# A change to a kernel

A Trainium2 kernel in Tile for eight cores. Each change is traced through the code before it is run; then its result is given, and at the end why.

## The inputs

From the reference program:

~~~python
D_MODEL = 2048
BATCH = 1
SEQ = 256
DEPTH = 1
N_MEM = 256
EPS = 1e-5
D_MIX = D_MODEL
D_A = D_MIX // 2
D_B = D_MIX - D_A
CHUNK = 128
A_GROUPS = 8
A_GROUP_DIM = D_A // A_GROUPS
HEAD_DIM = 64
B_Q_HEADS = D_B // HEAD_DIM
B_KV_HEADS = 2
B_GROUP = B_Q_HEADS // B_KV_HEADS
WINDOW = 128
BLOCK = 128
X_HEADS = 4
X_HEAD_DIM = D_MODEL // X_HEADS
D_FF = 5632
IN_COLS = 2 * D_A + D_B + 2 * B_KV_HEADS * HEAD_DIM
NEG = -1e30
kernel_name = "hybrid_sgu_swa_sink_macaron_layer"
_drawn_inputs = setup_float32
def setup_float32(seed: int = 0) -> dict:
    key = jax.random.key(0)
    ks = jax.random.split(key, 32)
    L, D, F = DEPTH, D_MODEL, D_FF
    def nrm(k, shape, scale):
        return jax.random.normal(k, shape, dtype=jnp.float32) * scale
    def gain(k, shape):
        return 1.0 + 0.05 * jax.random.normal(k, shape, dtype=jnp.float32)
    return {
        "x": nrm(ks[0], (BATCH, SEQ, D), 1.0),
        "mem": nrm(ks[1], (BATCH, N_MEM, D), 1.0),
        "g_ffn1": gain(ks[2], (L, D)),
        "w1_gate": nrm(ks[3], (L, D, F), D ** -0.5),
        "w1_up": nrm(ks[4], (L, D, F), D ** -0.5),
        "w1_down": nrm(ks[5], (L, F, D), F ** -0.5),
        "g_mix": gain(ks[6], (L, D)),
        "w_in": nrm(ks[7], (L, D, IN_COLS), D ** -0.5),
        "g_v": gain(ks[8], (L, D_A)),
        "w_s": nrm(ks[9], (L, A_GROUPS, CHUNK, CHUNK), 0.5 * CHUNK ** -0.5),
        "b_s": 1.0 + 0.1 * jax.random.normal(ks[10], (L, A_GROUPS, CHUNK), dtype=jnp.float32),
        "sinks": nrm(ks[11], (L, B_Q_HEADS), 0.5),
        "g_a_out": gain(ks[12], (L, D_A)),
        "g_b_out": gain(ks[13], (L, D_B)),
        "w_out": nrm(ks[14], (L, D_MIX, D), D_MIX ** -0.5),
        "g_x": gain(ks[15], (L, D)),
        "g_mem": gain(ks[16], (L, D)),
        "w_xq": nrm(ks[17], (L, D, D), D ** -0.5),
        "w_xkv": nrm(ks[18], (L, D, 2 * D), D ** -0.5),
        "w_xo": nrm(ks[19], (L, D, D), D ** -0.5),
        "g_ffn2": gain(ks[20], (L, D)),
        "w2_gate": nrm(ks[21], (L, D, F), D ** -0.5),
        "w2_up": nrm(ks[22], (L, D, F), D ** -0.5),
        "w2_down": nrm(ks[23], (L, F, D), F ** -0.5),
        "g_final": gain(ks[24], (D,)),
    }
def setup_float32(seed=0):
    import zlib
    import numpy as np
    out = dict(_drawn_inputs(seed))
    spreads = {}
    factors = {'g_v': 7.448, 'sinks': 4.316, 'g_x': 8.0, 'g_mem': 8.0, 'g_ffn2': 3.952}
    for name, (base, spread) in spreads.items():
        noise = np.random.default_rng([zlib.crc32(name.encode()), seed]).standard_normal(out[name].shape)
        drawn = base * np.exp(spread * noise) if base else spread * noise
        out[name] = __import__('jax').numpy.asarray(drawn.astype(out[name].dtype))
    for name, factor in factors.items():
        out[name] = (out[name] * factor).astype(out[name].dtype)
    return out
def setup_inputs():
    return {k: jnp.asarray(v).astype(jnp.bfloat16) for k, v in setup_float32(0).items()}
~~~

## The kernel

This version passes the check below. Parts that the changes do not touch are left out, as marked.

~~~python
# ... lines 1 to 7 stand in the diff
C8 = ("core_a", "core_b", "hbm")
C4 = ("core_a", "core_b")
AF = mybir.ActivationFunctionType
ALU = mybir.AluOpType
AX = mybir.AxisListType
ET = mybir.EngineType
G = [list(range(8))]
EPS = 1e-5
# ... lines 16 to 22 stand in the diff
        "g_v": (None, C8), "g_a_out": (None, C8), "g_b_out": (None, C8), "g_final": (C8,),
        "w_s": (None, C8, None, None), "b_s": (None, C8, None), "sinks": (None, C8),
    }
def _tables():
    q = np.arange(128)[:, None]
    k = np.arange(128)[None, :]
# ... lines 29 to 40 stand in the diff
    def ps(self, shape, dt=F32, name="bank"):
        return self.pp.tile(shape, dt, tag="b", name=name)
    def wload(self, out, in_):
        d = self.nc.sync.dma_start(out=out, in_=in_)
        q = self.wq
        if len(q) >= self.depth:
            self.tc.add_manual_dep(
                d.ins, q[-self.depth].ins.name,
                mybir.DependencyInfo(mybir.DependencyClass.Sync, mybir.DependencyReason.DATA),
                reason="queue depth")
        q.append(d)
        return d
    def rs_col(self, ss, n, inv, name):
        nc = self.nc
        t = self.sm.tile([128, n], F32, name=name + "_t")
        nc.vector.tensor_scalar(out=t[:], in0=ss, scalar1=inv, scalar2=EPS, op0=ALU.mult, op1=ALU.add)
        r = self.sm.tile([128, n], F32, name=name)
        nc.gpsimd.tensor_tensor(out=r[:], in0=t[:], in1=self.nhalf[:, 0:n], op=ALU.pow)
        return r
    def diag(self, col, n, name):
        d = self.tmp.tile([128, n, 128], F32, tag="diag", name=name)
        for i in range(n):
            self.nc.vector.tensor_scalar(out=d[:, i], in0=self.identF, scalar1=col[:, i:i + 1], scalar2=None, op0=ALU.mult)
        return d
    def bcast(self, d, n, out):
        p = self.ps([128, n * 128])
        self.nc.tensor.matmul(p[:], self.onesF[:], d[:].rearrange("p a b -> p (a b)"), start=True, stop=True)
        self.nc.vector.tensor_copy(out, p[:])
    def send(self, out, in_, pat="R p f -> S p R f", rearrange=False):
        cc = self.cc
        s = cc.sems[self.nsem]
        self.nsem += 1
        kw = {"rearrange": pat} if rearrange else {"repeat": pat}
        inc = cc.remote_dma_broadcast_einops(out, in_, remote_sem=s, **kw)
        return (s, inc, out)
    def recv(self, tok):
        s, inc, out = tok
        self.cc.wait_inc(s, inc, acquire=[out])
    FT = (320, 448, 576, 0, 128, 256)
    def load_gu(self, w, gate, up):
# ... lines 81 to 94 left out
    def load_down(self, wd, wdt, w):
        v = w[0].rearrange("(r f) c -> f r c", r=8)
        for j in range(5):
            self.wload(wd[:, :, j, :], v[self.FT[j]:self.FT[j] + 128])
        self.wload(wdt[:], v[256:320])
    def act_piece(self, gate, up, rows, rsb, dst):
        nc, tmp = self.nc, self.tmp
        t = tmp.tile([128, 256], F32, tag="gt", name="gt")
        nc.vector.tensor_tensor(out=t[0:rows], in0=gate, in1=rsb[0:rows], op=ALU.mult)
        s = tmp.tile([128, 256], F32, tag="gs", name="gs")
        nc.scalar.activation(s[0:rows], t[0:rows], AF.Silu)
        u = tmp.tile([128, 256], F32, tag="gup", name="gup")
# ... lines 107 to 115 stand in the diff
            tail = self.ps([128, 256], name="gut") if c == 1 else None
            def mm(j, ki):
                k = korder[ki]
                st, sp = ki == 0, ki == 15
                for x in range(2):
                    f = self.gu_cols(3 * c + j, x)
                    nc.tensor.matmul(banks[j][:, x], w[:, k, f:f + 128], rhs(k), start=st and x == 0, stop=sp, skip_group_check=True)
# ... lines 123 to 125 left out
            for ki in range(split):
# ... lines 127 to 130 left out
                if c == 0 and ki == 3 and mid is not None:
                    mid()
            if rsb is None:
                rsb = rsb_fn()
            for j in range(njs):
                for ki in range(split, 16):
# ... lines 137 to 172 stand in the diff
        ss1a = [rb.tile([128, 8, 1], F32, name="ss1a%d" % i) for i in range(2)]
        ssva = [rb.tile([128, 8, 1], F32, name="ssva%d" % i) for i in range(2)]
        ssya = [rb.tile([128, 8, 2], F32, name="ssya%d" % i) for i in range(2)]
        ss2a = rb.tile([128, 8, 1], F32, name="ss2a")
# ... lines 177 to 192 stand in the diff
        wsn = sm.tile([128, 128], BF, name="wsn")
        nc.gpsimd.dma_start(out=wsn[:], in_=ins["w_s"][0, 0])
        bsb = sm.tile([128, 128], BF, name="bsb")
        nc.gpsimd.dma_start(out=bsb[:], in_=ins["b_s"][0].to_broadcast([128, 128]))
        gfb = sm.tile([128, 256], BF, name="gfb")
# ... lines 198 to 226 stand in the diff
        V.tensor_copy(gT[:, 0:16], gp[:])
        gmix, gx, gf2 = gT[:, 32:34], gT[:, 34:36], gT[:, 36:38]
        gv, ga, gb = gT[:, 38:39], gT[:, 39:40], gT[:, 40:41]
        def transposes(src, dst, goff, k0, on_act):
            p = self.ps([128, 4, 256], BF, name="tp")
            for kk in range(4):
                for h in range(2):
                    nc.tensor.transpose(p[:, kk, h * 128:(h + 1) * 128], src[:, h, (k0 + kk) * 128:(k0 + kk + 1) * 128], identB[:])
            if not on_act:
                V.tensor_tensor(out=dst[:, k0:k0 + 4], in0=p[:], in1=gT[:, goff + k0:goff + k0 + 4].unsqueeze(2).to_broadcast([128, 4, 256]), op=ALU.mult)
            else:
                for kk in range(4):
                    S.activation(dst[:, k0 + kk], p[:, kk], AF.Copy, scale=gT[:, goff + k0 + kk:goff + k0 + kk + 1])
        for k0 in range(0, 16, 4):
            transposes(xn, xT, 0, k0, (k0 // 4) % 2 == 1)
# ... lines 242 to 248 stand in the diff
            for h in range(2):
                j1 = sm.tile([128, 2048], BF, tag="hgx", name="j1")
                S.activation(j1[:], xn[:, h], AF.Square, accum_out=ssx[:, h:h + 1])
# ... lines 252 to 446 stand in the diff
                        r, j = 2 * hd + d // 2, d % 2
                        mm(p[:, mt], Vall[j][:, r, mt * 128:(mt + 1) * 128], wxo[:, 2 * r + j], start=d == 0, stop=d == 3)
                S.copy(VW[:, 2 * hd:2 * hd + 2], p[:])
            h2 = sm.tile([128, 2, 256], F32, tag="hA", name="h2")
            hgx = sm.tile([128, 8, 256], FP, tag="hgx", name="hgx")
# ... lines 452 to 464 stand in the diff
                self.bcast(dy, 2, ryb[:].rearrange("p a b -> p (a b)"))
                ua = tmp.tile([128, 2, 2, 128], F32, tag="sc", name="ua")
                for ab in range(2):
                    V.tensor_tensor(out=ua[:, ab], in0=wp[:, 2 * ab:2 * ab + 2], in1=ryb[:, ab].unsqueeze(1).to_broadcast([128, 2, 128]), op=ALU.mult)
                V.tensor_tensor(out=ua[:, 0], in0=ua[:, 0], in1=ua[:, 1], op=ALU.add)
                V.tensor_tensor(out=h2[:, :, sl], in0=ua[:, 0], in1=h1[:, :, sl], op=ALU.add)
                dst = hgx[:].rearrange("p (s two) f -> p s two f", two=2)[:, :, h]
                for j in range(2):
# ... lines 473 to 483 stand in the diff
            for m in range(4):
                for k in range(16):
                    mm(qp[:, m], wxq[:, k, m * 128:(m + 1) * 128], Hx[:, k // 2, (k % 2) * 128:(k % 2 + 1) * 128], start=k == 0, stop=k == 15)
            qT = sm.tile([128, 4, 128], FP, name="qT")
            V.tensor_copy(qT[:, 0:2], qp[:, 0:2])
            S.copy(qT[:, 2:4], qp[:, 2:4])
# ... lines 490 to 500 left out
            pe2 = tmp.tile([128, 256], F32, tag="sc", name="pe2")
# ... lines 502 to 515 left out
            h3 = sm.tile([128, 2, 256], F32, tag="hB", name="h3")
# ... lines 517 to 538 left out
            for m in range(2):
                self.recv(t3[m])
            rs3b = sm.tile([128, 256], F32, tag="rsb", name="rs3b")
            def mid3():
                self.recv(ts3)
                st["d3"] = self.diag(self.rs_sum(ss3a, 2, 2048, "r3"), 2, "d3")
            def rsb3():
# ... lines 546 to 552 stand in the diff
                if i % 8 == 0:
                    self.recv(toks[j])
                for h in range(2):
                    mm(dn[:, h], a[:, h * 128:(h + 1) * 128], w, start=i == 0 and h == 0, stop=False, skip_group_check=True)
            for j in range(3, 6):
                self.recv(toks[j])
# ... lines 559 to 574 left out
                ob = big.tile([128, 8, 256], BF, tag="t8a" if h == 0 else "t8b", name="ob")
                V.tensor_scalar(out=ob[:], in0=F[h][:, :, 0:256], scalar1=rf[:, 0:1], scalar2=None, op0=ALU.mult)
                (nc.sync if h == 0 else nc.scalar).dma_start(out=self.out[0, h * 128:(h + 1) * 128, :], in_=ob[:].rearrange("p a b -> p (a b)"))
    def scaled_send(self, h, g, sl, hg, dst):
        for j in range(2):
            self.nc.vector.tensor_scalar(out=hg[:, j * 128:(j + 1) * 128], in0=h[:, j, sl], scalar1=g[:, j:j + 1], scalar2=None, op0=ALU.mult)
        return self.send(dst, hg[:])
    def ss_col(self, h, sl, onesB):
        nc = self.nc
        sq = self.tmp.tile([128, 2, 128], BF, tag="sq", name="sq")
# ... lines 585 to 589 left out
    def ss_send(self, h, sl, onesB, dst):
        p = self.ss_col(h, sl, onesB)
        c = self.sm.tile([128, 1], F32, tag="ssc", bufs=2, name="ssc")
        self.nc.vector.tensor_copy(c[:], p[:])
        return self.send(dst[:], c[:])
    def rs_sum(self, ssall, n, width, name):
        s = self.sm.tile([128, n], F32, name=name + "_s")
        self.nc.vector.tensor_reduce(out=s[:], in_=ssall[:].rearrange("p r n -> p n r"), axis=AX.X, op=ALU.add)
        return self.rs_col(s[:], n, 1.0 / width, name)
# ... lines 599 to 603 left out
        k.acts = k.sm
        with tc.manual_schedule():
            k.build()
~~~

## The check

Each version is built for the chip and then run in the instruction-level simulator with its race detector on. The run must end, and the outputs must be finite and agree with the reference within bounds. A version can fail by a data race, a semaphore race, a deadlock, NaN or inf, wrong values, a read of memory that it has not written, or a refusal by the build. The simulator fills memory that was never written with NaN and refuses most reads of bytes that still belong to an earlier tile. Tile gives a tile its slot at its first write; tiles of one tag take their slots in the order in which the code first writes them, while other ready work may be reordered; a deadlock over slots is found when the kernel is built.

## Change 1, to the kernel above

~~~diff
--- before.py
+++ after.py
@@ -1,7 +1,9 @@
+import ml_dtypes
 import numpy as np
 import concourse.tile as tile
 import concourse.bass as bass
 from concourse import mybir
+from concourse.masks import make_identity
 BF = mybir.dt.bfloat16
 FP = mybir.dt.float16
 F32 = mybir.dt.float32
@@ -16,7 +18,7 @@
 NEG = -1e30
 def input_shard_spec():
     return {
-        "w1_gate": (None, None, C8), "w1_up": (None, None, C8), "w1_down": (None, None, C8),
+        "w1_gate": (None, None, C8), "w1_up": (None, None, C8), "w1_down": (None, C8, None),
         "w2_gate": (None, None, C8), "w2_up": (None, None, C8), "w2_down": (None, None, C8),
         "w_out": (None, None, C8), "w_xo": (None, None, C8), "w_xq": (None, None, C4),
         "g_mix": (None, C8), "g_x": (None, C8), "g_ffn2": (None, C8),
@@ -29,12 +31,7 @@
     prev = np.where(k > q, 0.0, NEG)
     own = np.where(k <= q, 0.0, NEG)
     tri = (k >= q).astype(np.float64)
-    t = np.concatenate([np.eye(128), prev, own, tri], axis=1).astype(np.float32)
-    sel = np.zeros((8, 128, 128), np.float32)
-    for c in range(8):
-        for j in range(128):
-            sel[c, (c // 4) * 64 + j % 64, j] = 1.0
-    return t, sel.reshape(1024, 128)
+    return np.concatenate([prev, own, tri], axis=1).astype(ml_dtypes.bfloat16)
 class K:
     def __init__(self, tc, ins, outs):
         self.tc, self.nc, self.ins, self.out = tc, tc.nc, ins, outs[0]
@@ -107,9 +104,8 @@
         upr = rsb[128 - rows:128]
         nc.vector.tensor_tensor(out=u[0:rows], in0=up, in1=upr, op=ALU.mult)
         nc.vector.tensor_tensor(out=dst, in0=s[0:rows], in1=u[0:rows], op=ALU.mult)
-    def gate_up(self, w, rhs, korder, rsb_fn, split, mid=None):
+    def gate_up(self, w, rhs, korder, rsb_fn, split, mid=None, done=None):
         nc = self.nc
-        toks = []
         rsb = None
         for c, njs in enumerate((3, 2)):
             banks = [self.ps([128, 2, 256], name="gu") for _ in range(njs)]
@@ -137,36 +133,41 @@
                     mm(j, ki)
                 a = self.acts.tile([128, 256], FP, tag="act%d" % (3 * c + j), name="act")
                 self.act_piece(banks[j][:, 0], banks[j][:, 1], 128, rsb, a[:])
-                toks.append(self.send(self.actall[3 * c + j][:], a[:]))
+                done(3 * c + j, a)
             if tail is not None:
                 for ki in range(split, 16):
                     mmt(ki)
                 a = self.acts.tile([64, 256], FP, tag="act5", name="act")
                 self.act_piece(tail[0:64], tail[64:128], 64, rsb, a[:])
-                toks.append(self.send(self.actall[5][:], a[:]))
-        return toks
+                done(5, a)
     def down_steps(self, wd, wdt):
         for j in range(5):
             for r in range(8):
                 yield j, self.actall[j][:, r], wd[:, r, j]
         for r in range(8):
             yield 5, self.actall[5][:, r], wdt[:, r]
+    def fill(self, ns):
+        while ns > 0 and self.fillers:
+            try:
+                ns -= next(self.fillers[0])
+            except StopIteration:
+                self.fillers.pop(0)
     def build(self):
         tc, nc, ins = self.tc, self.nc, self.ins
         pid = nc.sync.partition_id()
-        self.wq, self.depth, self.nsem = [], 4, 0
+        pidv = nc.vector.partition_id()
+        self.wq, self.depth, self.nsem = [], 3, 0
+        self.fillers = []
         self.gu_groups = [(0, 2), (2, 4), (4, 8), (8, 12), (12, 16)]
-        tabs, sels = _tables()
-        tab_d = nc.inline_tensor(tabs, name="ktab")
-        sel_d = nc.inline_tensor(sels, name="ksel")
+        tab_d = nc.inline_tensor(_tables(), name="ktab")
         big, sm, tmp, rb = self.big, self.sm, self.tmp, self.rb
         mm, V, S, P = nc.tensor.matmul, nc.vector, nc.scalar, nc.gpsimd
         W1 = big.tile([128, 16, 1408], BF, tag="gu", name="W1")
-        WD1 = big.tile([128, 8, 5, 256], BF, tag="wd", name="WD1")
-        WD1t = big.tile([64, 8, 256], BF, tag="wdt", name="WD1t")
+        WD1 = big.tile([128, 5, 2048], BF, tag="wd", name="WD1")
+        WD1t = big.tile([64, 2048], BF, tag="wdt", name="WD1t")
         xT = big.tile([128, 16, 256], FP, tag="t8a", name="xT")
         xn = big.tile([128, 2, 2048], BF, tag="t8b", name="xn")
-        win_t = big.tile([128, 16, 640], BF, tag="win", name="win_t")
+        win_t = big.tile([128, 16, 576], BF, tag="win", name="win_t")
         self.actall = [rb.tile([128 if j < 5 else 64, 8, 256], FP, name="actall%d" % j) for j in range(6)]
         H0 = [rb.tile([128, 8, 256], FP, name="H0%d" % i) for i in range(2)]
         H1 = [rb.tile([128, 8, 256], FP, name="H1%d" % i) for i in range(2)]
@@ -177,16 +178,31 @@
         ss3a = rb.tile([128, 8, 2], F32, name="ss3a")
         ssfa = [rb.tile([128, 8, 1], F32, name="ssfa%d" % i) for i in range(2)]
         shared = self.actall + H0 + H1 + ss1a + ssva + ssya + ssfa + [ss2a, ss3a]
-        F, Pall, Kall, Vall = H0, H0[1][:, :, 0:256], self.actall[0:2], self.actall[2:4]
+        F, Pall = H0, H0[1][:, :, 0:256]
+        Kall, Vall, parts = self.actall[2:4], self.actall[4:5] + H1[1:2], self.actall[0:2]
+        Vall = self.actall[0:2]
         gsA = sm.tile([16, 128], BF, name="gsA")
         gsB = sm.tile([25, 128], BF, name="gsB")
         x = ins["x"][0]
-        nc.sync.dma_start(out=gsA[:], in_=ins["g_ffn1"].rearrange("a (k p) -> (a k) p", p=128))
-        tabF = sm.tile([128, 512], F32, name="tabF")
-        nc.scalar.dma_start(out=tabF[:], in_=tab_d[:, :])
+        nc.gpsimd.dma_start(out=gsA[:], in_=ins["g_ffn1"].rearrange("a (k p) -> (a k) p", p=128))
         for c in range(2):
             nc.sync.dma_start(out=xn[:, 0, c * 1024:(c + 1) * 1024], in_=x[0:128, c * 1024:(c + 1) * 1024])
             nc.scalar.dma_start(out=xn[:, 1, c * 1024:(c + 1) * 1024], in_=x[128:256, c * 1024:(c + 1) * 1024])
+        identF = sm.tile([128, 128], F32, name="identF")
+        make_identity(nc, identF[:])
+        identF = identF[:]
+        self.identF = identF
+        identB = sm.tile([128, 128], BF, name="identB")
+        V.tensor_copy(identB[:], identF)
+        identH = sm.tile([128, 128], FP, name="identH")
+        V.tensor_copy(identH[:], identF)
+        self.onesF = sm.tile([128, 128], F32, name="onesF")
+        P.memset(self.onesF[:], 1.0)
+        onesB = sm.tile([128, 1], BF, name="onesB")
+        P.memset(onesB[:], 1.0)
+        self.nhalf = sm.tile([128, 4], F32, name="nhalf")
+        P.memset(self.nhalf[:], -0.5)
+        self.load_gu(W1, ins["w1_gate"], ins["w1_up"])
         nc.gpsimd.dma_start(out=gsB[0:16], in_=ins["g_mem"].rearrange("a (k p) -> (a k) p", p=128))
         for r, n, nm in ((16, 2, "g_mix"), (18, 2, "g_x"), (20, 2, "g_ffn2"), (22, 1, "g_v"), (23, 1, "g_a_out"), (24, 1, "g_b_out")):
             nc.gpsimd.dma_start(out=gsB[r:r + n], in_=ins[nm].rearrange("a (k p) -> (a k) p", p=128))
@@ -198,29 +214,15 @@
         nc.gpsimd.dma_start(out=gfb[:], in_=ins["g_final"][:].unsqueeze(0).to_broadcast([128, 256]))
         sinkb = sm.tile([128, 2], BF, name="sinkb")
         nc.gpsimd.dma_start(out=sinkb[:], in_=ins["sinks"][:, :].to_broadcast([128, 2]))
-        self.load_gu(W1, ins["w1_gate"], ins["w1_up"])
-        self.load_down(WD1, WD1t, ins["w1_down"])
-        selF = sm.tile([128, 128], F32, name="selF")
-        self.wload(selF[:], sel_d[bass.ds(pid * 128, 128), :])
+        tab = sm.tile([128, 384], BF, name="tab")
+        nc.gpsimd.dma_start(out=tab[:], in_=tab_d[:, :])
+        wdv = ins["w1_down"][0]
+        for j in range(5):
+            self.wload(WD1[:, j], wdv[self.FT[j]:self.FT[j] + 128])
+        self.wload(WD1t[:], wdv[256:320])
         xo = sm.tile([128, 2, 256], BF, name="xo")
         self.wload(xo[:], x.rearrange("(h p) f -> p h f", p=128)[:, :, bass.ds(pid * 256, 256)])
         win = ins["w_in"][0].rearrange("(k p) f -> p k f", p=128)
-        for a in range(0, 16, 8):
-            for i in range(3):
-                self.wload(win_t[:, a:a + 8, i * 128:(i + 1) * 128], win[:, a:a + 8, bass.ds(pid * 128 + 1024 * i, 128)])
-            self.wload(win_t[:, a:a + 8, 384:640], win[:, a:a + 8, 3072:3328])
-        identF, mask = tabF[:, 0:128], tabF[:, 128:384]
-        self.identF = identF
-        identB = sm.tile([128, 128], BF, name="identB")
-        V.tensor_copy(identB[:], identF)
-        identH = sm.tile([128, 128], FP, name="identH")
-        V.tensor_copy(identH[:], identF)
-        self.onesF = sm.tile([128, 128], F32, name="onesF")
-        P.memset(self.onesF[:], 1.0)
-        onesB = sm.tile([128, 1], BF, name="onesB")
-        P.memset(onesB[:], 1.0)
-        self.nhalf = sm.tile([128, 4], F32, name="nhalf")
-        P.memset(self.nhalf[:], -0.5)
         gT = sm.tile([128, 41], F32, name="gT")
         gp = self.ps([128, 16], BF)
         nc.tensor.transpose(gp[:], gsA[:], identB[0:16, 0:16])
@@ -242,7 +244,7 @@
         rs1b = sm.tile([128, 256], F32, tag="rsb", name="rs1b")
         h0 = sm.tile([128, 2, 256], F32, tag="hA", name="h0")
         wsT = sm.tile([128, 128], FP, name="wsT")
-        selB = sm.tile([128, 128], FP, name="selB")
+        maskS = sm.tile([128, 2, 257], BF, name="maskS")
         ssx = sm.tile([128, 2], F32, name="ssx")
         st = {}
         def mid1():
@@ -252,195 +254,277 @@
             st["d"] = self.diag(self.rs_col(ssx[:], 2, 1.0 / 2048, "rsx"), 2, "dx")
         def rsb1():
             self.bcast(st["d"], 2, rs1b[:])
+            return rs1b
+        with tc.collective(replica_groups=G, shared_outs=[t[:] for t in shared], sems=44) as cc:
+            self.cc = cc
+            acts = {}
+            self.gate_up(W1, lambda k: xT[:, k], list(range(16)), rsb1, 8, mid1, acts.__setitem__)
+            memn = big.tile([128, 2, 2048], BF, tag="t8b", name="memn")
+            memd = ins["mem"][0].rearrange("(h p) f -> p h f", p=128)
+            kvraw = W1[:, :, 1152:1408]
+            for a in range(0, 16, 8):
+                self.wload(kvraw[:, a:a + 8], win[:, a:a + 8, 3072:3328])
+            for h in range(2):
+                self.wload(memn[:, h], memd[:, h])
+            for dst, i in ((128, 1), (0, 0), (320, 2)):
+                for a in range(0, 16, 8):
+                    self.wload(win_t[:, a:a + 8, dst:dst + 128], win[:, a:a + 8, bass.ds(pid * 128 + 1024 * i, 128)])
+            wxkv = W1[:, :, 640:1152]
+            xkv = ins["w_xkv"][0].rearrange("(k p) f -> p k f", p=128)
+            for i in range(2):
+                for a in range(0, 16, 8):
+                    self.wload(wxkv[:, a:a + 8, i * 256:(i + 1) * 256], xkv[:, a:a + 8, bass.ds(pid * 256 + 2048 * i, 256)])
+            h1 = sm.tile([128, 2, 256], F32, tag="hB", name="h1")
+            hg1 = [sm.tile([128, 256], FP, tag="hg", bufs=4, name="hg") for _ in range(2)]
+            part = [sm.tile([128, 8, 256], FP, tag="hgx" if h else "part", name="part") for h in range(2)]
+            t1, ts1, tpart = {}, {}, {}
+            def dmm(banks, h, m, k):
+                w = WD1t[:, m * 128:(m + 1) * 128] if k == 5 else WD1[:, k, m * 128:(m + 1) * 128]
+                a = acts[k][0:64] if k == 5 else acts[k]
+                mm(banks[m // 4][:, m % 4], w, a[:, h * 128:(h + 1) * 128], start=k == 0 and m % 4 == 0, stop=k == 5, skip_group_check=True)
+            def dsum(h):
+                sl = slice(h * 128, (h + 1) * 128)
+                self.recv(tpart[h])
+                dn = self.ps([128, 2, 128], name="dn")
+                for r in range(8):
+                    mm(dn[:].rearrange("p a b -> p (a b)"), identH[:], parts[h][:, r], start=r == 0, stop=r == 7)
+                V.scalar_tensor_tensor(out=h1[:, :, sl], in0=dn[:], scalar=0.5, in1=h0[:, :, sl], op0=ALU.mult, op1=ALU.add)
+                t1[h] = self.scaled_send(h1, gmix, sl, hg1[h], H0[h][:, :, 0:256])
+                ts1[h] = self.ss_send(h1, sl, onesB, ss1a[h])
+            def down(h, hook=None):
+                banks = [self.ps([128, 4, 128], name="dp") for _ in range(4)]
+                for k in range(3):
+                    for m in range(16):
+                        dmm(banks, h, m, k)
+                for b in range(4):
+                    for k in range(3, 6):
+                        for m in range(4 * b, 4 * b + 4):
+                            dmm(banks, h, m, k)
+                    src = banks[b][:].rearrange("p a b -> p (a b)")
+                    dst = part[h][:, 2 * b:2 * b + 2].rearrange("p a b -> p (a b)")
+                    if b % 2 == 0:
+                        S.copy(dst, src)
+                    else:
+                        V.tensor_copy(dst, src)
+                    if hook is not None:
+                        hook(b)
+                tpart[h] = self.send(parts[h][:], part[h][:], "R p S f -> S p R f", True)
+            down(0)
+            xop = self.ps([128, 2, 256], BF)
+            for j in range(2):
+                for h in range(2):
+                    nc.tensor.transpose(xop[:, j, h * 128:(h + 1) * 128], xo[:, h, j * 128:(j + 1) * 128], identB[:])
+            S.copy(h0[:], xop[:])
             gp2 = self.ps([128, 25], BF)
             nc.tensor.transpose(gp2[:], gsB[:], identB[0:25, 0:25])
             V.tensor_copy(gT[:, 16:41], gp2[:])
             wp = self.ps([128, 128], BF)
             nc.tensor.transpose(wp[:], wsn[:], identB[:])
-            V.tensor_tensor(out=wsT[:], in0=wp[:], in1=tabF[:, 384:512], op=ALU.mult)
-            V.tensor_copy(selB[:], selF[:])
-            return rs1b
-        with tc.collective(replica_groups=G, shared_outs=[t[:] for t in shared], sems=40) as cc:
-            self.cc = cc
-            toks = self.gate_up(W1, lambda k: xT[:, k], list(range(16)), rsb1, 8, mid1)
-            memn = big.tile([128, 2, 2048], BF, tag="t8b", name="memn")
-            memd = ins["mem"][0].rearrange("(h p) f -> p h f", p=128)
-            for h in range(2):
-                self.wload(memn[:, h], memd[:, h])
-            wxkv = big.tile([128, 16, 512], BF, tag="gu", name="wxkv")
-            xkv = ins["w_xkv"][0].rearrange("(k p) f -> p k f", p=128)
-            for a in range(0, 16, 8):
-                for i in range(2):
-                    self.wload(wxkv[:, a:a + 8, i * 256:(i + 1) * 256], xkv[:, a:a + 8, bass.ds(pid * 256 + 2048 * i, 256)])
-            xop = self.ps([128, 2, 256], BF)
-            for j in range(2):
-                for h in range(2):
-                    nc.tensor.transpose(xop[:, j, h * 128:(h + 1) * 128], xo[:, h, j * 128:(j + 1) * 128], identB[:])
-            V.tensor_copy(h0[:], xop[:])
-            dn = self.ps([128, 2, 256], name="dn")
-            steps = list(self.down_steps(WD1, WD1t))
-            h1 = sm.tile([128, 2, 256], F32, tag="hB", name="h1")
-            hg1 = [sm.tile([128, 256], FP, tag="hg", bufs=4, name="hg") for _ in range(2)]
-            cut = 24
-            for i, (j, a, w) in enumerate(steps[:cut]):
-                if i % 8 == 0:
-                    self.recv(toks[j])
-                for m in range(2):
-                    mm(dn[:, m], w[:, m * 128:(m + 1) * 128], a, start=i == 0 and m == 0, stop=False, skip_group_check=True)
-            for j in range(3, 6):
-                self.recv(toks[j])
-            t1, ts1 = [], []
-            for h in range(2):
-                sl = slice(h * 128, (h + 1) * 128)
-                for i, (j, a, w) in enumerate(steps[cut:]):
-                    for m in range(2):
-                        mm(dn[:, m, sl], w[:, m * 128:(m + 1) * 128], a[:, sl], start=False, stop=i == 23, skip_group_check=True)
-                V.scalar_tensor_tensor(out=h1[:, :, sl], in0=dn[:, :, sl], scalar=0.5, in1=h0[:, :, sl], op0=ALU.mult, op1=ALU.add)
-                t1.append(self.scaled_send(h1, gmix, sl, hg1[h], H0[h][:, :, 0:256]))
-                ts1.append(self.ss_send(h1, sl, onesB, ss1a[h]))
+            V.tensor_tensor(out=wsT[:], in0=wp[:], in1=tab[:, 256:384], op=ALU.mult)
+            for g in range(2):
+                V.tensor_copy(maskS[:, g, 0:256], tab[:, 0:256])
+                V.tensor_scalar(out=maskS[:, g, 256:257], in0=sinkb[:, g:g + 1], scalar1=8.0, scalar2=None, op0=ALU.mult)
+            V.tensor_copy(win_t[:, :, 256:320], kvraw[:, :, bass.ds((pidv // 4) * 64 + 128, 64)])
+            for i in range(2):
+                V.tensor_copy(win_t[:, :, 448 + i * 64:512 + i * 64], kvraw[:, :, bass.ds((pidv // 4) * 64, 64)])
             memT = big.tile([128, 16, 256], FP, tag="t8a", name="memT")
             ssm = sm.tile([128, 2], F32, name="ssm")
             rsmb = sm.tile([128, 256], F32, name="rsmb")
             kvs = sm.tile([128, 4, 256], FP, name="kvs")
-            def mem_prep():
-                for k0 in range(0, 16, 4):
-                    transposes(memn, memT, 16, k0, (k0 // 4) % 2 == 1)
-                for h in range(2):
-                    j2 = sm.tile([128, 2048], BF, tag="hgx", name="j2")
-                    S.activation(j2[:], memn[:, h], AF.Square, accum_out=ssm[:, h:h + 1])
-                d = self.diag(self.rs_col(ssm[:], 2, 1.0 / 2048, "rsm"), 2, "dm")
-                self.bcast(d, 2, rsmb[:])
+            def hook1(b):
+                if b == 1:
+                    dsum(0)
+            down(1, hook1)
+            for k0 in range(0, 16, 4):
+                transposes(memn, memT, 16, k0, (k0 // 4) % 2 == 1)
+            for h in range(2):
+                j2 = sm.tile([128, 2048], BF, tag="hgx", name="j2")
+                S.activation(j2[:], memn[:, h], AF.Square, accum_out=ssm[:, h:h + 1])
+            rsm = self.rs_col(ssm[:], 2, 1.0 / 2048, "rsm")
+            zsb = [sm.tile([128, 3, 128], FP, name="zsb%d" % h) for h in range(2)]
+            vs = [sm.tile([128, 64], FP, name="vs%d" % h) for h in range(2)]
+            gu_ = [sm.tile([128, 128], FP, name="gu%d" % h) for h in range(2)]
+            gvn = [sm.tile([128, 128], F32, name="gvn%d" % h) for h in range(2)]
+            yg = [sm.tile([128, 2, 128], FP, tag="hg", bufs=4, name="yg") for _ in range(2)]
+            D = [dict(), dict()]
+            def win_v(h):
+                self.recv(t1[h])
+                zv = D[h]["zv"] = self.ps([128, 192], name="zv")
+                for k in range(16):
+                    mm(zv[:], H0[h][:, k // 2, (k % 2) * 128:(k % 2 + 1) * 128], win_t[:, k, 128:320], start=k == 0, stop=k == 15)
+            def win_z(h, i):
+                if i == 0:
+                    D[h]["z"] = self.ps([128, 3, 128], name="z")
+                c = (0, 320, 448)[i]
+                for k in range(16):
+                    mm(D[h]["z"][:, i], win_t[:, k, c:c + 128], H0[h][:, k // 2, (k % 2) * 128:(k % 2 + 1) * 128], start=k == 0, stop=k == 15)
+            def rs1(h):
+                self.recv(ts1[h])
+                r = D[h]["r1"] = self.rs_sum(ss1a[h], 1, 2048, "r1%d" % h)
+                D[h]["d1"] = self.diag(r, 1, "d1")
+            def rs1bc(h):
+                r1b = D[h]["r1b"] = sm.tile([128, 128], F32, name="r1b%d" % h)
+                self.bcast(D[h]["d1"], 1, r1b[:])
+            def evac_v(h):
+                zv, r1 = D[h]["zv"], D[h]["r1"]
+                S.activation(gvn[h][:], zv[:, 0:128], AF.Gelu, scale=r1[:, 0:1])
+                sqv = tmp.tile([128, 128], BF, tag="sqv", name="sqv")
+                ssv = sm.tile([128, 1], F32, name="ssv%d" % h)
+                S.activation(sqv[:], gvn[h][:], AF.Square, accum_out=ssv[:])
+                D[h]["tsv"] = self.send(ssva[h][:], ssv[:])
+                V.tensor_scalar(out=vs[h][:], in0=zv[:, 128:192], scalar1=r1[:, 0:1], scalar2=None, op0=ALU.mult)
+            def evac_u(h):
+                V.tensor_tensor(out=zsb[h][:, 0], in0=D[h]["z"][:, 0], in1=D[h]["r1b"][:], op=ALU.mult)
+                S.activation(gu_[h][:], zsb[h][:, 0], AF.Gelu)
+            def evac_qk(h):
+                V.tensor_tensor(out=zsb[h][:, 1:3], in0=D[h]["z"][:, 1:3], in1=D[h]["r1b"][:].unsqueeze(1).to_broadcast([128, 2, 128]), op=ALU.mult)
+            def mask_mm(h):
+                o = 0 if h else 128
+                D[h]["sp"] = [self.ps([128, 257], name="sp") for _ in range(2)]
+                for g in range(2):
+                    mm(D[h]["sp"][g][:, 0:257 - o], identB[:], maskS[:, g, o:257], start=True, stop=False, skip_group_check=True)
+            def scores(h):
+                for g in range(2):
+                    o = slice(g * 64, g * 64 + 64)
+                    for b in range(h + 1):
+                        mm(D[h]["sp"][g][:, b * 128:(b + 1) * 128], zsb[h][o, 1], zsb[b][o, 2], start=False, stop=b == h, skip_group_check=True)
+            def softmax(h):
+                n = 128 * (h + 1)
+                sp = D[h]["sp"]
+                mx = sm.tile([128, 2], F32, name="mx%d" % h)
+                den = sm.tile([128, 2], F32, name="den%d" % h)
+                pr = tmp.tile([128, 2, 257], F32, tag="pr", bufs=2, name="pr")
+                pn = tmp.tile([128, 2, 256], FP, tag="pn", bufs=2, name="pn")
+                for g in range(2):
+                    V.tensor_reduce(out=mx[:, g:g + 1], in_=sp[g][:, 0:n + 1], axis=AX.X, op=ALU.max)
+                V.tensor_scalar(out=mx[:], in0=mx[:], scalar1=-0.125, scalar2=None, op0=ALU.mult)
+                for g in range(2):
+                    S.activation(pr[:, g, 0:n + 1], sp[g][:, 0:n + 1], AF.Exp, scale=0.125, bias=mx[:, g:g + 1], accum_out=den[:, g:g + 1])
+                V.reciprocal(den[:], den[:])
+                for g in range(2):
+                    V.tensor_scalar(out=pn[:, g, 0:n], in0=pr[:, g, 0:n], scalar1=den[:, g:g + 1], scalar2=None, op0=ALU.mult)
+                D[h]["pn"] = pn
+            def ptrans(h):
+                nb = h + 1
+                pt = self.ps([128, 4, 128], FP, name="pt")
+                for g in range(2):
+                    for b in range(nb):
+                        nc.tensor.transpose(pt[:, g * nb + b], D[h]["pn"][:, g, b * 128:(b + 1) * 128], identH[:])
+                pT = D[h]["pT"] = tmp.tile([128, 4, 128], FP, tag="pT", bufs=2, name="pT")
+                V.tensor_copy(pT[:, 0:2 * nb], pt[:, 0:2 * nb])
+            def av(h):
+                nb = h + 1
+                op = self.ps([128, 128], name="op")
+                for g in range(2):
+                    for b in range(nb):
+                        mm(op[g * 64:(g + 1) * 64], vs[b][:], D[h]["pT"][:, g * nb + b], start=b == 0, stop=b == h)
+                V.tensor_scalar(out=yg[h][:, 1], in0=op[:], scalar1=gb, scalar2=None, op0=ALU.mult)
+                sq = D[h]["sq"] = tmp.tile([128, 2, 128], BF, tag="sqy", bufs=2, name="sqy")
+                S.activation(sq[:, 1], op[:], AF.Square)
+            def gate1(h):
+                self.recv(D[h]["tsv"])
+                rv = self.rs_sum(ssva[h], 1, 1024, "rv%d" % h)
+                vn = D[h]["vn"] = tmp.tile([128, 128], FP, tag="vn", bufs=2, name="vn")
+                V.tensor_scalar(out=vn[:], in0=gvn[h][:], scalar1=rv[:, 0:1], scalar2=None, op0=ALU.mult)
+            def gate2(h):
+                yp = self.ps([128, 128], name="yp")
+                mm(yp[:], D[h]["vn"][:], wsT[:], start=True, stop=True)
+                sv = tmp.tile([128, 128], F32, tag="sv", name="sv")
+                V.scalar_tensor_tensor(out=sv[:], in0=yp[:], scalar=gv, in1=bsb[:], op0=ALU.mult, op1=ALU.add)
+                V.scalar_tensor_tensor(out=yg[h][:, 0], in0=sv[:], scalar=ga, in1=gu_[h][:], op0=ALU.mult, op1=ALU.mult)
+                ya = D[h]["ya"] = tmp.tile([128, 128], F32, tag="ya", bufs=2, name="ya")
+                V.tensor_tensor(out=ya[:], in0=sv[:], in1=gu_[h][:], op=ALU.mult)
+            def ysend(h):
+                D[h]["ty"] = self.send(H1[h][:], yg[h][:].rearrange("p a b -> p (a b)"))
+                sq = D[h]["sq"]
+                S.activation(sq[:, 0], D[h]["ya"][:], AF.Square)
+            def ssy(h):
+                sp = self.ps([128, 2], name="ssyp")
+                for i in range(2):
+                    mm(sp[:, i:i + 1], D[h]["sq"][:, i], onesB[:], start=True, stop=True)
+                t = sm.tile([128, 2], F32, name="ssy%d" % h)
+                V.tensor_copy(t[:], sp[:])
+                D[h]["tsy"] = self.send(ssya[h][:], t[:])
+            tK, tV = {}, {}
             def kv(i):
                 p = self.ps([128, 256], name="kvp")
                 for k in range(16):
                     mm(p[:], wxkv[:, k, i * 128:(i + 1) * 128], memT[:, k], start=k == 0, stop=k == 15)
+                    yield 131
                 V.tensor_tensor(out=kvs[:, i], in0=p[:], in1=rsmb[:], op=ALU.mult)
-            mem_prep()
-            zsb = [sm.tile([128, 4, 128], FP, tag="zsb", bufs=2, name="zsb") for _ in range(2)]
-            kd = [sm.tile([128, 128], FP, name="kd%d" % h) for h in range(2)]
-            vs = [sm.tile([128, 64], FP, name="vs%d" % h) for h in range(2)]
-            gu_ = [sm.tile([128, 128], FP, name="gu%d" % h) for h in range(2)]
-            gvn = [sm.tile([128, 128], F32, name="gvn%d" % h) for h in range(2)]
-            tsv = []
-            for h in range(2):
-                self.recv(t1[h])
-                z = self.ps([128, 4, 128], name="z")
-                zv = self.ps([128, 128], name="zv")
-                for k in range(16):
-                    mm(zv[:], H0[h][:, k // 2, (k % 2) * 128:(k % 2 + 1) * 128], win_t[:, k, 128:256], start=k == 0, stop=k == 15)
-                ws_ = [0, 256, 384, 512]
-                for i in range(4):
-                    for k in range(16):
-                        mm(z[:, i], win_t[:, k, ws_[i]:ws_[i] + 128], H0[h][:, k // 2, (k % 2) * 128:(k % 2 + 1) * 128], start=k == 0, stop=k == 15)
-                self.recv(ts1[h])
-                r1 = self.rs_sum(ss1a[h], 1, 2048, "r1%d" % h)
-                d1 = self.diag(r1, 1, "d1")
-                r1b = tmp.tile([128, 128], F32, tag="r1b", name="r1b")
-                self.bcast(d1, 1, r1b[:])
-                S.activation(gvn[h][:], zv[:], AF.Gelu, scale=r1[:, 0:1])
-                sqv = tmp.tile([128, 128], BF, tag="sqv", name="sqv")
-                ssv = sm.tile([128, 1], F32, name="ssv%d" % h)
-                S.activation(sqv[:], gvn[h][:], AF.Square, accum_out=ssv[:])
-                tsv.append(self.send(ssva[h][:], ssv[:]))
-                V.tensor_tensor(out=zsb[h][:], in0=z[:], in1=r1b[:].unsqueeze(1).to_broadcast([128, 4, 128]), op=ALU.mult)
-                S.activation(gu_[h][:], zsb[h][:, 0], AF.Gelu)
-                kp = self.ps([128, 192], name="kp")
-                mm(kp[:, 0:128], selB[:], zsb[h][:, 2], start=True, stop=True)
-                mm(kp[:, 128:192], zsb[h][:, 3], selB[:, 0:64], start=True, stop=True)
-                V.tensor_copy(kd[h][:], kp[:, 0:128])
-                V.tensor_copy(vs[h][:], kp[:, 128:192])
-            kv(0)
-            kv(1)
-            tK = [self.send(Kall[i][:], kvs[:, i]) for i in range(2)]
-            wo2 = big.tile([128, 32, 256], BF, tag="win", name="wo2")
-            wout, wxo = wo2[:, 0:16], wo2[:, 16:32]
+                if i < 2:
+                    tK[i] = self.send(Kall[i][:], kvs[:, i])
+                else:
+                    tV[i - 2] = self.send(Vall[i - 2][:], kvs[:, i])
+            win_v(0)
+            dsum(1)
+            rs1(0)
+            win_z(0, 0)
+            rs1bc(0)
+            evac_v(0)
+            win_z(0, 1)
+            win_z(0, 2)
+            evac_u(0)
+            evac_qk(0)
+            win_v(1)
+            rs1(1)
+            mask_mm(0)
+            scores(0)
+            win_z(1, 0)
+            rs1bc(1)
+            evac_v(1)
+            evac_u(1)
+            softmax(0)
+            win_z(1, 1)
+            win_z(1, 2)
+            evac_qk(1)
+            gate1(0)
+            ptrans(0)
+            gate2(0)
+            mask_mm(1)
+            scores(1)
+            softmax(1)
+            av(0)
+            ysend(0)
+            gate1(1)
+            self.bcast(self.diag(rsm, 2, "dm"), 2, rsmb[:])
+            self.fillers = [kv(i) for i in range(4)]
+            self.fill(500)
+            ssy(0)
+            self.fill(1000)
+            gate2(1)
+            ptrans(1)
+            self.fill(500)
+            av(1)
+            ysend(1)
+            self.fill(500)
+            ssy(1)
+            self.fill(4300)
+            wout = big.tile([128, 16, 256], BF, tag="t8b", name="wout")
+            wxo = W1[:, :, 1152:1408]
             for dst, nm in ((wout, "w_out"), (wxo, "w_xo")):
                 for a in range(0, 16, 8):
                     self.wload(dst[:, a:a + 8], ins[nm][0].rearrange("(k p) f -> p k f", p=128)[:, a:a + 8])
-            wxq = big.tile([128, 16, 512], BF, tag="wd", name="wxq")
-            ty, tsy = [], []
-            yg = [sm.tile([128, 2, 128], FP, tag="hg", bufs=4, name="yg") for _ in range(2)]
-            for h in range(2):
-                nk = 128 * (h + 1)
-                sp = [self.ps([128, 256], name="sp") for _ in range(2)]
-                for g in range(2):
-                    o = slice(g * 64, g * 64 + 64)
-                    for b in range(h + 1):
-                        mm(sp[g][:, b * 128:(b + 1) * 128], zsb[h][o, 1], kd[b][o], start=True, stop=True)
-                mk = mask if h == 1 else mask[:, 128:256]
-                sc = tmp.tile([128, 2, 256], F32, tag="sc", name="sc")
-                for g in range(2):
-                    V.scalar_tensor_tensor(out=sc[:, g, 0:nk], in0=sp[g][:, 0:nk], scalar=0.125, in1=mk, op0=ALU.mult, op1=ALU.add)
-                mx = sm.tile([128, 2], F32, name="mx%d" % h)
-                V.tensor_reduce(out=mx[:], in_=sc[:, :, 0:nk], axis=AX.X, op=ALU.max)
-                V.tensor_tensor(out=mx[:], in0=mx[:], in1=sinkb[:], op=ALU.max)
-                ng = sm.tile([128, 2], F32, name="ng%d" % h)
-                V.tensor_scalar(out=ng[:], in0=mx[:], scalar1=-1.0, scalar2=None, op0=ALU.mult)
-                es = sm.tile([128, 2], F32, name="es%d" % h)
-                den = sm.tile([128, 2], F32, name="den%d" % h)
-                pr = tmp.tile([128, 2, 256], FP, tag="pr", name="pr")
-                for g in range(2):
-                    S.activation(pr[:, g, 0:nk], sc[:, g, 0:nk], AF.Exp, bias=ng[:, g:g + 1], accum_out=den[:, g:g + 1])
-                    S.activation(es[:, g:g + 1], sinkb[:, g:g + 1], AF.Exp, bias=ng[:, g:g + 1])
-                V.tensor_tensor(out=den[:], in0=den[:], in1=es[:], op=ALU.add)
-                V.reciprocal(den[:], den[:])
-                pt = self.ps([128, 4, 128], FP, name="pt")
-                for g in range(2):
-                    for b in range(h + 1):
-                        nc.tensor.transpose(pt[:, g * 2 + b], pr[:, g, b * 128:(b + 1) * 128], identH[:])
-                pT = tmp.tile([128, 4, 128], FP, tag="pT", name="pT")
-                for g in range(2):
-                    V.tensor_copy(pT[:, 2 * g:2 * g + h + 1], pt[:, 2 * g:2 * g + h + 1])
-                op = self.ps([128, 2, 64], name="op")
-                for g in range(2):
-                    for b in range(h + 1):
-                        mm(op[:, g], pT[:, 2 * g + b], vs[b][:], start=b == 0, stop=b == h)
-                on = tmp.tile([128, 2, 64], FP, tag="on", name="on")
-                for g in range(2):
-                    V.tensor_scalar(out=on[:, g], in0=op[:, g], scalar1=den[:, g:g + 1], scalar2=None, op0=ALU.mult)
-                ssy = sm.tile([128, 2], F32, name="ssy%d" % h)
-                sqo = tmp.tile([128, 128], BF, tag="sqv", name="sqo")
-                S.activation(sqo[:], on[:].rearrange("p a b -> p (a b)"), AF.Square, accum_out=ssy[:, 1:2])
-                self.recv(tsv[h])
-                rv = self.rs_sum(ssva[h], 1, 1024, "rv%d" % h)
-                vn = tmp.tile([128, 128], FP, tag="vn", name="vn")
-                V.tensor_scalar(out=vn[:], in0=gvn[h][:], scalar1=rv[:, 0:1], scalar2=None, op0=ALU.mult)
-                yp = self.ps([128, 256], name="yp")
-                mm(yp[:, 0:128], vn[:], wsT[:], start=True, stop=True)
-                ybp = self.ps([128, 128], FP, name="ybp")
-                nc.tensor.transpose(ybp[:], on[:].rearrange("p a b -> p (a b)"), identH[:])
-                sv = tmp.tile([128, 128], F32, tag="sv", name="sv")
-                V.scalar_tensor_tensor(out=sv[:], in0=yp[:, 0:128], scalar=gv, in1=bsb[:], op0=ALU.mult, op1=ALU.add)
-                ya = tmp.tile([128, 128], F32, tag="ya", name="ya")
-                V.tensor_tensor(out=ya[:], in0=sv[:], in1=gu_[h][:], op=ALU.mult)
-                V.tensor_scalar(out=yg[h][:, 0], in0=ya[:], scalar1=ga, scalar2=None, op0=ALU.mult)
-                V.tensor_scalar(out=yg[h][:, 1], in0=ybp[:], scalar1=gb, scalar2=None, op0=ALU.mult)
-                ty.append(self.send(H1[h][:], yg[h][:].rearrange("p a b -> p (a b)")))
-                sqa = tmp.tile([128, 128], BF, tag="sqv", name="sqa")
-                S.activation(sqa[:], ya[:], AF.Square)
-                mm(yp[:, 128:129], sqa[:], onesB[:], start=True, stop=True)
-                V.tensor_copy(ssy[:, 0:1], yp[:, 128:129])
-                tsy.append(self.send(ssya[h][:], ssy[:]))
-            kv(2)
-            kv(3)
-            tV = [self.send(Vall[i][:], kvs[:, 2 + i]) for i in range(2)]
+            wxq = big.tile([128, 16, 512], BF, tag="win", name="wxq")
             wxqv = ins["w_xq"][0].rearrange("(k p) f -> p k f", p=128)
             for a in range(0, 16, 4):
                 self.wload(wxq[:, a:a + 4], wxqv[:, a:a + 4])
+            W2 = W1
+            w2g, w2u = [ins[n][0].rearrange("(k p) f -> p k f", p=128) for n in ("w2_gate", "w2_up")]
+            gr = [(0, 4), (4, 8), (8, 12), (12, 16)]
+            for a, b in gr:
+                self.wload(W2[:, a:b, 256:576], w2g[:, a:b, 0:320])
+                self.wload(W2[:, a:b, 0:256], w2u[:, a:b, 0:256])
             Kown = sm.tile([128, 2, 2, 256], FP, name="Kown")
             for i in range(2):
                 self.recv(tK[i])
                 nc.sync.dma_start(out=Kown[:, :, i], in_=Kall[i][:, bass.ds((pid // 2) * 2, 2), :])
-            W2 = big.tile([128, 16, 1408], BF, tag="gu", name="W2")
-            self.gu_groups = [(0, 4), (4, 8), (8, 12), (12, 16)]
-            self.load_gu(W2, ins["w2_gate"], ins["w2_up"])
-            WD2 = big.tile([128, 8, 5, 256], BF, tag="wd", name="WD2")
-            WD2t = big.tile([64, 8, 256], BF, tag="wdt", name="WD2t")
-            self.load_down(WD2, WD2t, ins["w2_down"])
-            for i in range(2):
-                self.recv(tV[i])
-            VW = big.tile([128, 8, 256], FP, tag="t8b", name="VW")
+            VW = big.tile([128, 8, 256], BF, tag="t8a", name="VW")
             def vw(hd):
+                if hd == 0:
+                    self.fill(1e9)
+                    for i in range(2):
+                        self.recv(tV[i])
                 p = self.ps([128, 2, 256], name="vwp")
                 for mt in range(2):
                     for d in range(4):
@@ -452,13 +536,13 @@
             ss2c = sm.tile([128, 8, 1], F32, name="ss2c")
             for h in range(2):
                 sl = slice(h * 128, (h + 1) * 128)
-                self.recv(ty[h])
+                self.recv(D[h]["ty"])
                 wp = self.ps([128, 4, 128], name="wp")
                 for ab in range(2):
                     for m in range(2):
                         for r in range(8):
                             mm(wp[:, 2 * ab + m], wout[:, ab * 8 + r, m * 128:(m + 1) * 128], H1[h][:, r, ab * 128:(ab + 1) * 128], start=r == 0, stop=r == 7)
-                self.recv(tsy[h])
+                self.recv(D[h]["tsy"])
                 ry = self.rs_sum(ssya[h], 2, 1024, "ry%d" % h)
                 dy = self.diag(ry, 2, "dy")
                 ryb = tmp.tile([128, 2, 128], F32, tag="ryb", name="ryb")
@@ -473,11 +557,18 @@
                     V.tensor_scalar(out=dst[:, :, j * 128:(j + 1) * 128], in0=h2[:, j, sl].unsqueeze(1).to_broadcast([128, 4, 128]), scalar1=gx[:, j:j + 1], scalar2=None, op0=ALU.mult)
                 c = self.ss_col(h2, sl, onesB)
                 V.tensor_copy(ss2c[:].rearrange("p (s two) f -> p s two f", two=2)[:, :, h, 0], c[:, 0:1].to_broadcast([128, 4]))
-                vw(2 * h)
+                if h == 0:
+                    self.fill(4200)
             tq = self.send(H0[0][:, :, 0:256], hgx[:], "R p S f -> S p R f", True)
             ts2 = self.send(ss2a[:], ss2c[:], "R p S f -> S p R f", True)
-            vw(1)
-            vw(3)
+            for hd in range(4):
+                vw(hd)
+            for a, b in gr:
+                self.wload(W2[:, a:b, 1024:1408], w2g[:, a:b, 320:704])
+                self.wload(W2[:, a:b, 576:1024], w2u[:, a:b, 256:704])
+            WD2 = big.tile([128, 8, 5, 256], BF, tag="wd", name="WD2")
+            WD2t = big.tile([64, 8, 256], BF, tag="wdt", name="WD2t")
+            self.load_down(WD2, WD2t, ins["w2_down"])
             self.recv(tq)
             Hx = H0[0]
             qp = self.ps([128, 4, 128], name="qp")
@@ -546,7 +637,11 @@
                 self.bcast(st["d3"], 2, rs3b[:])
                 return rs3b
             ko = [2 * r for r in range(8)] + [2 * r + 1 for r in range(8)]
-            toks = self.gate_up(W2, lambda k: H1[k % 2][:, k // 2], ko, rsb3, 8, mid3)
+            toks = {}
+            def act_send(j, a):
+                toks[j] = self.send(self.actall[j][:], a[:])
+            self.gate_up(W2, lambda k: H1[k % 2][:, k // 2], ko, rsb3, 8, mid3, act_send)
+            cut = 24
             steps = list(self.down_steps(WD2, WD2t))
             dn = self.ps([128, 2, 256], name="dn")
             for i, (j, a, w) in enumerate(steps[:cut]):
~~~

### Trace

1. Hunks in order.
 - Imports; `w1_down` is now sharded on rows; the tables shrink to bf16 prev/own/tri.
 - `gate_up` hands each activation to `done`; `fill` drains generators.
 - WD1 becomes [128,5,2048], WD1t [64,2048], win_t 576 wide. `Vall` ends as `actall[0:2]`, the same as `parts`.
 - The identity is built on chip; `load_gu` moves earlier; win loads move later; sel and tabF go.
 - `sems=44`. FFN1 down becomes local partials, sent to `parts` and summed by identity matmuls.
 - The mixer is split into stages; mask and sink go in through PSUM; V and K columns are picked by `pidv`.
 - kv become generators; wout, wxo, wxq, W2 and VW take new places (t8b, W1 columns, win, t8a).
 - `vw` moves after the `tq` send; FFN2 uses `act_send`.

2. FFN1 shapes. A core's `w1_down` is [704,2048]. FT starts 320, 448, 576, 0, 128 take 128 rows each, and `wdv[256:320]` takes 64; 576+128=704, so every row is loaded once. `dmm` pairs acts[k] with WD1[:,k]. Its output m lands in bank m//4, column block m%4. Each bank is 4*128*4=2048 bytes. `start` is set only at k=0, m%4==0: m=0 clears the bank's bits, m=1..3 overwrite, and k=1..5 add. The Trainium skill's PSUM page supports one clear per bank with disjoint columns after it. The last trip, k=5, uses 64 rows on both sides.

3. Does each partial reach the right core? part[h][:,2b:2b+2] holds m=4b..4b+3, so slot S holds m=2S, 2S+1, which are features 256S..256S+255. The send `"R p S f -> S p R f"` puts R's piece at parts[h][:,R]. `dsum` adds eight pieces into 256 columns, (2,128), matching h1[:,:,sl]. h0 is copied and gT[:,16:41] is filled after down(0), before hook1 at b=1 of down(1). That order stands.

4. PSUM slots and slot order. down(1) holds four banks, and hook1 adds dn and one ss bank. In the mixer the peak is near five: zv, two sp, z, a bcast bank. A paused kv holds one more. hgx goes j1, j1, part[1], j2, j2, hgx; first writes come in that order, and j2 needs only the part[1] send, which waits for nothing later. diag goes d1(0), bcast, d1(1), bcast, dm: each is consumed before the next write.

5. Can a remote V write land in `parts` while another core still sums them? `Vall = self.actall[0:2]` is exactly that memory. Core X sends kvs after `kv(2)` matmuls. On X's PE these follow win_v(0) and win_v(1), whose reads of H0 are behind `self.recv(t1[h])`, the full count from all cores. Core Y sends t1[h] from hg1, made from h1, which reads dn after Y's matmuls on parts[h]. So every core's reads of both parts precede any V write. Matmuls start and complete in program order, per the Trainium skill's TensorE page, so the chain holds.

6. Later reuse of the same buffers. FFN2 activations go to actall[0..5] after t3 from all cores; h3 needs VW and the attention that reads Kown, hence Vall and Kall were read. tq writes H0[0] after recv of ty[0] and ty[1]; Y's ty[0] follows win_z(0,*), its last reads of H0[0]. H1 first receives yg. No overlap found.

7. Semaphores: FFN1 loses six activation sends and gains two tpart; the sequence otherwise keeps its sends. Demand falls by four while the allotment rises to 44. Each send takes its own index.

8. win_t coverage: columns 0:128 u, 128:256 v, 256:320 V head, 320:448 q, 448:512 and 512:576 K twice. All 576 are written. kvraw is w_in 3072:3328: K at (pid//4)*64, V 128 further. Two q heads per core and eight per KV head give pid//4. With K doubled, `zsb[h][o,1]` and `zsb[b][o,2]` share partitions o, for g=0 and g=1.

9. Mask through PSUM. h=0: o=128, sp[:,0:129] gets own and sink*8; n+1=129. h=1: 257 columns, prev, own, sink. Scores add with start=False onto bits the mask matmul set in the same columns. A bank takes 512 fp32. Zero times -1e30 stays finite; Exp with scale 0.125 and bias -0.125*max gives 0 there, and the sink column enters `accum_out`. Could the 64-row scores collide with the 128-row mask in one bank? g=0 and g=1 have separate banks, and the skill's measured collision is between different row tiles of one tiling mode; a full-array matmul shares rows with the 64-row tile. This closes less firmly than the rest.

10. `av` writes op[0:64] and op[64:128]: disjoint quadrants, so the second `start` leaves the first half alone. op is [feature, token], gb is per feature, and sq[:,i] against onesB yields token columns. ssy's two groups each finish in one matmul, so the second clear loses no data. gate1, gate2, av, ysend run in dependency order for both h.

11. Generators: one kv is 16*131=2096. Fills of 500, 1000, 500, 500, 4300 take 4+8+4+4+33=53 steps, so kv 0, 1 and 2 have sent, and tK[0], tK[1] exist before `self.recv(tK[i])`. The fill(4200) at h=0 finishes the last 11, so tV[1] exists before `vw(0)` receives it.

12. W1 reuse. kvraw and wxo take 1152:1408, wxkv 640:1152, early W2 0:576. Early W2 misses wxkv, which kv(3) still reads. The late loads, 576:1024 and 1024:1408, follow all `vw`. Tail chunk 256:320: gate at 512:576, up at 576:640, contiguous as tail[0:64], tail[64:128] want. `gu_cols` is left out, so the other offsets rest on that agreement. VW replaces memT in t8a only after fill(1e9); wout replaces memn after its transposes and squares; wxq replaces win_t after win_z(1,2).

13. Space: part adds 4096, pr about 3088, pn 2048, pT and sqy 1024 each; win returns 2048, tabF, sel and kd more. Net is several KiB. The pools' bufs are left out, so no total forms. GpSimd gets no PSUM operand; the VectorE instructions reading PSUM take one such tensor each. The use of VW as BF is in left-out lines; FP beside BF operands already appears with WD and acts.

14. Forecast: no printed fault found. The riskiest new access is the V write into `parts`, closed by `self.recv(t1[h])` in `win_v` ahead of kv on PE. Remaining doubt: space, the mixed row tiling and hidden tags. A pass is expected.

Verdict before the run: it passes the check (chance of passing: 77 in 100).

### Result

The version passed the check.

## Why change 1 passed

A near version deadlocked:

~~~text
concourse.bass_interp.DeadlockException: Deadlock detected!
Tile d1_899 (needed by I-900, InstTensorScalarPtr from kernel.py::60) is waiting for a slot of tag 'diag' of pool 'tmp' (bufs=1); all of that tag's slots are held by dm_839.
Tile wxq_1235 (needed by I-1236, InstDMACopy from kernel.py::41) is waiting for a slot of tag 'win' of pool 'big' (bufs=1); all of that tag's slots are held by win_t_120.
If the tiles on a line above must be live at the same time, raise bufs= for their tag or give some of them another tag.
Core 0, ins I-920, InstMatmult from kernel.py::64 deadlocked waiting for instruction I-900, InstTensorScalarPtr from kernel.py::60 to complete in instruction I-920
[cut]
~~~

From that version to this one:

~~~diff
--- before.py
+++ after.py
@@ -341,5 +341,5 @@
                 j2 = sm.tile([128, 2048], BF, tag="hgx", name="j2")
                 S.activation(j2[:], memn[:, h], AF.Square, accum_out=ssm[:, h:h + 1])
-            dm = self.diag(self.rs_col(ssm[:], 2, 1.0 / 2048, "rsm"), 2, "dm")
+            rsm = self.rs_col(ssm[:], 2, 1.0 / 2048, "rsm")
             zsb = [sm.tile([128, 3, 128], FP, name="zsb%d" % h) for h in range(2)]
             vs = [sm.tile([128, 64], FP, name="vs%d" % h) for h in range(2)]
@@ -488,5 +488,5 @@
             ysend(0)
             gate1(1)
-            self.bcast(dm, 2, rsmb[:])
+            self.bcast(self.diag(rsm, 2, "dm"), 2, rsmb[:])
             self.fillers = [kv(i) for i in range(4)]
             self.fill(500)
~~~

The easiest place to break was the one slot of tag 'diag' in pool 'tmp' (`bufs=1`). `rs1(0)` fills it with d1, `rs1bc(0)` reads it on the TensorEngine, `rs1(1)` and `rs1bc(1)` repeat this, and only then does `self.bcast(self.diag(rsm, 2, "dm"), 2, rsmb[:])` write dm and read it at once. Each tile's only reader is therefore issued before the next tile needs the slot. What crosses the mixer is `rsm`, a small tile of `sm`.

The near version wrote dm right after the `j2` squares and read it only after `gate1(1)`. Its message names the slot: d1 waits, and the slot is "held by dm_839". The blocked matmul I-920 waits for I-900, which writes d1; likely it is the broadcast in `rs1bc(0)`. dm's own broadcast stands later on the same engine, behind d1's, so the slot was never freed. The `wxq` line likely follows from that, since `win_t` still had blocked readers.

The deciding rule, from the message and Tile's slot rule, is that, with each engine's order fixed by `tc.manual_schedule()`, the last read of a one-slot tag's holder must not stand behind the work that waits for the slot. The starting kernel's `mem_prep` kept it too, building d and broadcasting it in consecutive lines.

The new remote V writes into `parts` stay safe through `win_v`'s reads of H0 behind `self.recv(t1[h])`.

The trace in hindsight. The forecast was right. Step 4 decided the point that the near version broke: "d1(0), bcast, d1(1), bcast, dm" is the order of the code, with each tile read before the next write. It treated this in one clause and did not single it out as the riskiest place; step 14 chose the V write into `parts`, also soundly closed. The recounts hold: 4+8+4+4+33=53 fill steps with 11 left, 704 rows, four fewer sends.

Step 6's order for the FFN2 activations rests on left-out lines (t3, h3), as does step 13's remark on VW. The pass settles space and the build's acceptance; it does not settle the mixed row tiling of step 9 for the chip.

To carry over. When work under `tc.manual_schedule()` is split into stages that share a one-slot tag, list that tag's tiles by first write and check that each one's last reader is issued before the next tile's first write and consumers on the same engine; carrying the small input and building the large tile beside its reader keeps this.
